# A change to a kernel

A Trainium2 kernel in raw Bass. Each change is traced through the code before it is run; then its result is given, and at the end why.

## The inputs

From the reference program:

~~~python
D_MODEL = 1024
BATCH = 1
SEQ = 256
DEPTH = 1
HEAD_DIM = 64
NSA_HEADS = 8
NSA_KV_GROUPS = 2
NSA_HPG = NSA_HEADS // NSA_KV_GROUPS
NSA_WIDTH = NSA_HEADS * HEAD_DIM
NSA_KV_COLS = NSA_KV_GROUPS * HEAD_DIM
FOX_HEADS = 8
FOX_WIDTH = FOX_HEADS * HEAD_DIM
CMP_BLOCK = 32
CMP_STRIDE = 16
CMP_HIDDEN = 256
SEL_BLOCK = 64
SEL_TOPN = 16
SEL_Q_BLOCK = 32
WINDOW = 512
Q_BLOCK = 128
N_EXPERTS = 32
TOP_K = 4
D_FF = D_MODEL
SWIGLU_LIMIT = 7.0
SWIGLU_ALPHA = 1.702
RMS_EPS = 1e-6
NEG_INF = -1e30
FORCED_SCORE = 1e9
S1 = NSA_WIDTH
S2 = S1 + 6 * NSA_KV_COLS
S3 = S2 + 3 * NSA_HEADS
S4 = S3 + 3 * FOX_WIDTH
S5 = S4 + FOX_HEADS
D_IN = S5 + 2 * D_MODEL
kernel_name = 'hybrid_nsa_fox_moe_block'
~~~

The reference program's inputs, by name, type and shape:

~~~text
x: float32 [1, 256, 1024]
g_attn: float32 [1, 1024]
w_in: float32 [1, 1024, 4896]
qn_nsa: float32 [1, 64]
kn_cmp: float32 [1, 64]
kn_sel: float32 [1, 64]
kn_win: float32 [1, 64]
pos_cmp_k: float32 [1, 32, 64]
w_ck1: float32 [1, 2048, 256]
b_ck1: float32 [1, 256]
w_ck2: float32 [1, 256, 64]
b_ck2: float32 [1, 64]
pos_cmp_v: float32 [1, 32, 64]
w_cv1: float32 [1, 2048, 256]
b_cv1: float32 [1, 256]
w_cv2: float32 [1, 256, 64]
b_cv2: float32 [1, 64]
b_nsa_gate: float32 [1, 24]
qn_fox: float32 [1, 64]
kn_fox: float32 [1, 64]
b_forget: float32 [1, 8]
w_up_nsa: float32 [1, 512, 1024]
w_up_fox: float32 [1, 512, 1024]
b_merge: float32 [1, 2048]
w_out: float32 [1, 1024, 1024]
g_mlp: float32 [1, 1024]
w_router: float32 [1, 1024, 32]
b_router: float32 [1, 32]
w_e_gate: float32 [1, 32, 1024, 1024]
b_e_gate: float32 [1, 32, 1024]
w_e_up: float32 [1, 32, 1024, 1024]
b_e_up: float32 [1, 32, 1024]
w_e_down: float32 [1, 32, 1024, 1024]
b_e_down: float32 [1, 32, 1024]
~~~

## The kernel

This version passes the check below. Parts that the changes do not touch are left out, as marked.

~~~python
import itertools
from contextlib import ExitStack
import concourse.bass as bass
from concourse import mybir
ALU = mybir.AluOpType
ACT = mybir.ActivationFunctionType
F32 = mybir.dt.float32
F32R = mybir.dt.float32r
I32 = mybir.dt.int32
AX = mybir.AxisListType
P = 128
T = 256
NT = T // P
D = 1024
KD = D // P
DH = 64
# ... lines 17 to 22 left out
E = 32
C = 64
# ... lines 25 to 32 left out
EX_SLOTS = len(EX_ORDER)
IN_HEADS = EX_SLOTS
STEPS = 4
# ... lines 36 to 42 left out
def build(nc, a, out):
    with ExitStack() as ctx:
        def sb(name, shape, dt=F32):
            return ctx.enter_context(nc.sbuf_tensor(name, shape, dt))
        def sem(name):
            return ctx.enter_context(nc.semaphore(name))
        banks = [ctx.enter_context(nc.psum_tensor(f"bank{i}", [P, 512], F32)) for i in range(4)]
        bank45 = ctx.enter_context(nc.psum_tensor("bank45", [P, 2, 512], F32))
        bank67 = ctx.enter_context(nc.psum_tensor("bank67", [P, 2, 512], F32))
        PJ = [banks[0], banks[1]]
        S = [banks[2], banks[3]]
        TB = [bank45[:, 0, :], bank45[:, 1, :]]
        OB = [bank67[:, 0, :], bank67[:, 1, :]]
# ... lines 56 to 63 left out
        with ExitStack() as parts:
            w_hi, w_lo = (parts.enter_context(nc.sbuf_tensor(n, [P, KD, 512], F32R)) for n in ("w_hi", "w_lo"))
            hT_hi, hT_lo = (parts.enter_context(nc.sbuf_tensor(n, [P, KD, T], F32R)) for n in ("hT_hi", "hT_lo"))
        ring = sb("ring", [P, EX_SLOTS, 4096])
        spare = sb("spare", [P, 2, 4096])
        x = sb("x", [P, NT, D])
        with ExitStack() as parts:
            oT_hi = parts.enter_context(nc.sbuf_tensor("oT_hi", [P, 4, 2, T], F32R))
        xn = sb("xn", [P, NT, D])
        rows = ring[:, 7, :]
        with ExitStack() as parts:
            oT_lo = parts.enter_context(nc.sbuf_tensor("oT_lo", [P, 4, 2, T], F32R))
        with ExitStack() as parts:
            parts.enter_context(nc.sbuf_tensor("expert_rows", [P, 1536], F32))
            bias_parts = parts.enter_context(nc.sbuf_tensor("bias_parts", [P, 2, 512], F32R))
        OT_PLACE = (0, 3, 1, 2)
        heads = sb("heads", [P, 7200])
        hT = heads[:, 4096:6144].rearrange("p (k t) -> p k t", t=T)
        e_bias = heads[:, 2048:3072].rearrange("p (m n) -> p m n", m=2)
        late = ring[:, 6, :]
        work = sb("work", [P, 2304])
# ... lines 85 to 89 left out
        ident = sb("ident", [P, P])
        causal = sb("causal", [P, T])
        upto = sb("upto", [P, P])
        before = upto
# ... lines 94 to 97 left out
        slot_no = sb("slot_no", [P, C])
        t_pos = sb("t_pos", [P, NT])
        small = sb("small", [P, 760])
        route = heads[:, 5632:5632 + (ROUNDS * E + 2 * STEPS) * 4]
# ... lines 102 to 104 left out
        e_sel = sb("e_sel", [P, 2, 2 * C], F32R)
# ... lines 106 to 124 left out
        mergeT = late[:, :].rearrange("p (c t) -> p c t", t=T)
        def feat(off, n):
            return heads[0:DE, off:off + n * T].rearrange("p (h t) -> p h t", t=T)
        qT = heads[:, 0:1024].rearrange("p (i t) -> p i t", t=T)
        ksT, kwT = heads[:, 1024:1280], heads[:, 1280:1536]
        fqT, fkT = feat(3072, HF), feat(5120, HF)
        yT_hi, yT_lo = hT_hi, hT_lo
        def hb(off, n=512):
            return heads[:, off:off + n]
        hflat_x = heads[:, 0:2048]
        ex_lead = [hflat_x[:, 512 * i:512 * i + 512].rearrange("p (k s) -> p k s", s=2 * C) for i in range(2)]
        ex_tail = hflat_x[:, 1024:1536].rearrange("p (k s) -> p k s", s=2 * C)
        e_g, e_sig, kept_0, e_h, e_y = (hb(2560 + 512 * i) for i in range(5))
# ... lines 138 to 144 stand in the diff
        sm = [work[:, 384 * i:384 * i + 384] for i in range(2)]
        pr = [work[:, 768 + 384 * i:1152 + 384 * i] for i in range(2)]
        prT = [work[:, 1536 + 384 * i:1920 + 384 * i] for i in range(2)]
        cur = [0]
        def sm_(n, shape=None, **kw):
            v = small[:, cur[0]:cur[0] + n]
            cur[0] += n
            assert cur[0] <= 760
            return v.rearrange(shape, **kw) if shape else v
# ... lines 154 to 159 left out
        sums = sm_(48, "p (n t) -> p n t", t=NT)
# ... lines 161 to 164 left out
        tot = sm_(8)
# ... lines 166 to 171 left out
        ck64 = late[0:NC, 3456:3456 + G * DH]
        ck_sq = late[0:NC, 3600:3728]
        vc16 = late[0:NC, 3728:3856]
        kcT = late[:, 3856:3856 + NC]
        spread = late[0:NC, 3904:3904 + P]
        brow = late[0:1, 1856:1856 + B_ALL]
# ... lines 178 to 183 stand in the diff
        comb = work[:, 448:512].rearrange("p (t e) -> p t e", t=NT)
        hot = work[:, 1536:1792].rearrange("p (t u s) -> p t u s", t=NT, u=2)
        hotw = work[:, 640:896].rearrange("p (t u s) -> p t u s", t=NT, u=2)
# ... lines 187 to 193 stand in the diff
            "vec_in", "small_in", "ebias_in", "bdown_in", "out_sent"))
        gain_rows_in, kv_lead_in, w_c2_in, w_r_in = map(sem, ("gain_rows_in", "kv_lead_in", "w_c2_in", "w_r_in"))
        gain_turned, gain_kept = sem("gain_turned"), sem("gain_kept")
        ring_in = [sem(f"ring_in{i}") for i in range(EX_SLOTS)] + [sem("in_heads")]
        spare_in = [sem(f"spare_in{i}") for i in range(2)]
        second_in, quarter_done = [sem(f"second_half_in{i}") for i in range(3)], sem("first_quarter_done")
# ... lines 200 to 224 left out
        squared, xn_ready, summed, lg_moved, lg_exp, comb_made = map(sem, ("squared", "xn_ready", "summed", "lg_moved", "lg_exp", "comb_made"))
        lg_done, sel_made, pos_done, route_made, comb_turned, combT_made = map(sem, (
            "lg_done", "sel_made", "pos_done", "route_made", "comb_turned", "combT_made"))
# ... lines 228 to 232 left out
        half_done = {m: sem(f"expert_{m}_half_done") for m in ("gate", "up", "down")}
        mat_done = {m: sem(f"expert_{m}_done") for m in ("gate", "up", "down")}
        g_made, sig_made, up_read, eh_made, eh_turned, ehT_made = map(sem, (
            "g_made", "sig_made", "up_read", "eh_made", "eh_turned", "ehT_made"))
        y_kept, spread_done, added, rows_added = map(sem, (
            "y_kept", "spread_done", "added", "rows_added"))
        last_in = [sem(f"last_down_{h}_second_half_in") for h in range(2)]
        last_down, last_spread, last_added = sem("last_down_half"), sem("last_spread"), sem("last_added")
        kept_in = sem("kept_row_in")
# ... lines 242 to 290 left out
        MERGE, UP, OUT, N_PIECES = N_SPLIT, N_SPLIT + 16, N_SPLIT + 16 + KD, N_SPLIT + 16 + 2 * KD
# ... lines 292 to 312 left out
        def split_piece(j):
# ... lines 314 to 325 left out
            kk = j - OUT
# ... lines 327 to 333 left out
        def wait_block(eng, name):
            s, v = arrives[name]
            eng.wait_ge(ring_in[s], v)
        BODY = [("gate", 0, 0), ("down", 0, 1), ("down", 1, 1), ("gate", 1, 0), ("up", 0, 0), ("up", 1, 0)]
        LAST_BODY = [("gate", 0, 0), ("gate", 1, 0), ("up", 0, 0), ("up", 1, 0), ("down", 0, 1), ("down", 1, 1)]
        HEAD = [("gate", 0), ("up", 0), ("gate", 1), ("up", 1)]
# ... lines 340 to 349 left out
        def col(ap, n):
            return ap.unsqueeze(2).to_broadcast([ap.shape[0], ap.shape[1], n])
        @block.sync
        def _(sp):
            for t in range(NT):
                sp.dma_start(x[:, t, :], a["x"][0, P * t:P * t + P, :]).then_inc(x_in[t], 16)
            def load(name, pieces):
                for u, (src, c0, w) in enumerate(pieces):
                    part = slice(DH * u, DH * u + DH) if name == "up_nsa" else slice(0, P)
                    sp.dma_start(view[name][part, :, c0:c0 + w], src).then_inc(ring_in[slot_of[name]], 16)
# ... lines 360 to 362 left out
            sp.dma_start(view["kv"][:, 4:8, :], w_in[:, 4:8, C_KV:C_KV + 512]).then_inc(ring_in[slot_of["kv"]], 16)
# ... lines 364 to 368 left out
            for r0, name in ((R_QN, "qn_nsa"), (R_KC, "kn_cmp"), (R_KS, "kn_sel"), (R_KW, "kn_win"),
                             (R_QF, "qn_fox"), (R_KF, "kn_fox")):
                n = G if r0 in (R_QN, R_KC, R_KS, R_KW) else 1
                sp.dma_start(vrow[r0:r0 + 1, 0:n * DH].rearrange("r (u d) -> r u d", u=n),
                             a[name].unsqueeze(1).to_broadcast([1, n, DH])).then_inc(vec_in, 16)
# ... lines 374 to 383 left out
            def source(m, h, e):
                src = a[ex_src[m]][0, bass.ds(e, 1)] if not isinstance(e, int) else a[ex_src[m]][0, e:e + 1]
                return src.rearrange("o (h p k) n -> h p (o k n)", h=2, p=P)[h]
            def load_half(m, h, e, place):
                s = EX_ORDER[place % EX_SLOTS]
                sp.dma_start(ring[:, s, :], source(m, h, e)).then_inc(ring_in[s], 16)
            def load_part(m, h, e, place, i):
                s = EX_ORDER[place % EX_SLOTS]
                part = slice(2048 * i, 2048 * i + 2048)
                sp.dma_start(ring[:, s, part], source(m, h, e)[:, part]).then_inc(ring_in[s], 16)
            def load_quarters(h):
                s = EX_ORDER[ex_place("down", h, STEPS - 1) % EX_SLOTS]
                for i in range(2):
                    part = slice(2048 * i, 2048 * i + 2048)
                    sp.dma_start(ring[:, s, part], source("down", h, E - 1)[:, part]).then_inc((ring_in[s], last_in[h])[i], 16)
# ... lines 399 to 405 left out
            def load_as_used(m, h, e, place):
                n = place - EX_SLOTS
                of, half = HEAD[n]
                user = ((half_done, mat_done)[half][of], 1)
# ... lines 410 to 412 left out
                sp.dma_start(ring[:, EX_ORDER[n], 2048:4096], source(m, h, e)[:, 2048:4096]).then_inc(second_in[n], 16)
            def load_spares():
                for h in range(2):
                    sp.dma_start(spare[:, h, :], source("gate", h, E - STEPS)).then_inc(spare_in[h], 16)
# ... lines 417 to 422 left out
            def expert_body(base, u, last=False, body=BODY):
# ... lines 424 to 430 left out
                freed_by = [(half_done["up"], prev), (mat_done["up"], prev), (half_done["gate"], now),
                            (half_done["down"], prev), (mat_done["down"], prev), (mat_done["gate"], now)]
                for i, (m, h, back) in enumerate(body):
                    if last and m == "gate":
                        continue
                    place = len(BODY) * u - 2 + i
                    first = isinstance(it, int) and it == 1
                    if first and m == "down":
                        if h == 0:
                            load_by_halves()
                        continue
                    if isinstance(it, int) and place - EX_SLOTS in range(len(second_in)):
                        load_as_used(m, h, e, place)
                        continue
                    if first and place < EX_SLOTS:
                        for user in ex_freed[place]:
                            sp.wait_ge(*user)
                    else:
# ... lines 449 to 455 stand in the diff
                if name == "up_nsa":
                    load_spares()
                    expert_head(0, 1)
                if name == "cv1":
                    sp.wait_ge(squared, NT)
                elif name == "out1":
                    sp.wait_ge(o_done, 2)
# ... lines 463 to 468 stand in the diff
                if name not in ("kv", "kw", "q"):
                    load(name, pieces)
                if name == "fq":
                    load_late()
                if name == "fv":
                    for q in range(4):
                        for m, bias in enumerate(("b_e_gate", "b_e_up")):
# ... lines 476 to 478 left out
            for u in range(1, STEPS):
                expert_body(0, u)
            with sp.Fori(STEPS, E - STEPS, STEPS) as base:
                for u in range(STEPS):
# ... lines 483 to 487 left out
            last_base = sp.snap(sp.to_reg(more + (E - STEPS)), min_val=E - STEPS, max_val=ROUNDS * E - STEPS)
            with sp.If(total > E):
                with sp.Fori(E - STEPS, last_base, STEPS) as base:
                    for u in range(STEPS):
                        expert_body(base, u)
            for u in range(STEPS):
                expert_body(last_base, u, u == 0, LAST_BODY if u == STEPS - 1 else BODY)
            sp.wait_ge(mat_done["up"], last_step)
# ... lines 496 to 510 left out
        def _(pool):
            n = [0]
            def step(ins):
                n[0] += 1
                ins.then_inc(pool_step, 1)
                pool.wait_ge(pool_step, n[0])
            nc.gpsimd.memset(vrow, 1.0).then_inc(vrow_set, 1)
            step(nc.gpsimd.memset(minus_half, -0.5))
            step(nc.gpsimd.memset(ident[:, :], 0.0))
            nc.gpsimd.affine_select(out=ident[:, :], in_=ident[:, :], compare_op=ALU.not_equal, fill=1.0,
# ... lines 521 to 524 left out
            step(nc.gpsimd.iota(causal[:, :], pattern=[[1, T]], base=0, channel_multiplier=0,
                                allow_small_or_imprecise_dtypes=True))
            nc.gpsimd.affine_select(out=causal[:, :], in_=causal[:, :], compare_op=ALU.is_ge, fill=NEG,
                                    base=P, pattern=[[-1, T]], channel_multiplier=1)
            nc.gpsimd.iota(t_pos[:, :], pattern=[[P, NT]], base=0, channel_multiplier=1,
                           allow_small_or_imprecise_dtypes=True)
            nc.gpsimd.iota(slot_no[:, :], pattern=[[1, C]], base=0, channel_multiplier=0,
                           allow_small_or_imprecise_dtypes=True)
            nc.gpsimd.iota(round_off[:, :], pattern=[[-C, ROUNDS]], base=-1, channel_multiplier=0,
# ... lines 534 to 544 left out
            def invert():
# ... lines 546 to 548 left out
                nc.gpsimd.tensor_tensor(r, r, minus_half[0:r.shape[0], 0:r.shape[1]], ALU.pow).then_inc(inv_made, 1)
# ... lines 550 to 584 left out
        def _(act):
            n = [0]
            def step(ins):
                n[0] += 1
                ins.then_inc(a_step, 1)
                act.wait_ge(a_step, n[0])
# ... lines 591 to 683 left out
            def keep_merge(c):
                act.wait_ge(merge_done, c + 1)
                nc.scalar.activation(mergeT[:, c, :], PJ[c % 2][:, 0:T], ACT.Tanh, scale=0.5,
# ... lines 687 to 697 left out
            def keep_high_o(mix):
                act.wait_ge(o_done, mix + 1)
                for j in range(2):
                    nc.scalar.activation(oT_hi[:, OT_PLACE[2 * mix + j]], OB[j].rearrange("p (k t) -> p k t", k=2),
                                         ACT.Copy).then_inc(oT_hi_made, 1)
            for i in range(PAIRS):
# ... lines 704 to 707 left out
                    act.wait_ge(s_max, m + 1)
                    nc.scalar.activation(sm[u][:, 0:P], sm[u][:, 0:P], ACT.Exp, scale=-1.0, bias=nmx[:, u, 0:1],
                                         accum_out=sums[:, m, 0:1])
                    nc.scalar.activation(sm[u][:, P:384], sm[u][:, P:384], ACT.Exp, scale=-1.0, bias=nmx[:, u, 1:2],
                                         accum_out=sums[:, m, 1:2]).then_inc(p_made, 1)
                keep_merge(EARLY + i)
# ... lines 714 to 720 stand in the diff
                act.wait_ge(y_made, c + 1)
                nc.scalar.activation(yT_hi[:, c, :], LIFT[c][:, 0:T], ACT.Copy).then_inc(yT_hi_made, 1)
            for kk in range(4, KD):
                act.wait_ge(out_used, kk - 3)
                keep_high(OUT + kk)
                if kk == 5:
# ... lines 727 to 739 left out
            def keep_hot(done, dst=hotT):
                act.wait_ge(hotw_turned, done)
                nc.scalar.activation(dst, bank45[:, 1, 0:T].rearrange("p (t q) -> p t q", t=NT), ACT.Copy).then_inc(hotT_made, 1)
# ... lines 743 to 745 left out
            def expert(it, first, ends=False):
                if not first:
                    keep_hot(it)
                    if not ends:
# ... lines 750 to 752 left out
                if ends:
# ... lines 754 to 758 left out
            for u in range(1, STEPS):
                expert(u, False)
            more = act.value_load(total_i[0:1, 2:3], min_val=0, max_val=ROUNDS * E - E)
            last_base = act.snap(act.to_reg(more + (E - STEPS)), min_val=E - STEPS, max_val=ROUNDS * E - STEPS)
            with act.Fori(STEPS, last_base, STEPS) as base:
                for u in range(STEPS):
                    expert(base + u, False)
            for u in range(STEPS):
                expert(last_base + u, False, u == STEPS - 1)
# ... lines 768 to 770 left out
            for i, (c, t, h) in enumerate(POOL_ADDS):
# ... lines 772 to 774 left out
        def _(dve):
            n = [0]
            def step(ins):
                n[0] += 1
                ins.then_inc(v_step, 1)
                dve.wait_ge(v_step, n[0])
# ... lines 781 to 788 left out
            def keep_hT_tile(gain_col, bank_list, base, t, js=(0, 1)):
                for j in js:
                    dve.wait_ge(xn_turned, base + 2 * t + j + 1)
                    nc.vector.tensor_tensor(hT[:, 4 * j:4 * j + 4, P * t:P * t + P],
                                            bank_list[2 * t + j][:, :].rearrange("p (k q) -> p k q", k=4),
                                            col(vcol[:, gain_col + 4 * j:gain_col + 4 * j + 4], P), ALU.mult).then_inc(hT_made, 1)
# ... lines 795 to 828 left out
            def head_scale(i, c0, n_heads, dst):
                dve.wait_ge(inv_made, n_inv[0])
                nc.vector.tensor_tensor(dst, PROJ[i][:, c0:c0 + n_heads * DH].rearrange("p (h d) -> p h d", d=DH),
                                        col(rrq[:, 0:n_heads], DH), ALU.mult).then_inc(proj_read_v, 1)
# ... lines 833 to 917 left out
            nc.vector.tensor_tensor(before[:, :], upto[:, :], ident[:, :], ALU.subtract).then_inc(order_made, 1)
            nc.vector.tensor_copy(b_router, OB[0][:, 32:64])
            nc.vector.tensor_copy(fk_tok[:, :, :, DH], OB[0][:, 0:16].rearrange("p (t h) -> p t h", t=NT)).then_inc(f_placed, 1)
# ... lines 921 to 959 left out
            nc.vector.tensor_tensor(c3, c3, col(csum, NC), ALU.subtract).then_inc(cs_max, 1)
# ... lines 961 to 970 left out
            nc.vector.tensor_tensor(c3, c3, col(csum, NC), ALU.mult).then_inc(cp_made, 1)
            keep_unit(9)
            dve.wait_ge(cp_turned, 1)
            nc.vector.tensor_copy(cpT, S[1][:, 0:T].rearrange("p (t q) -> p t q", t=NT)).then_inc(cpT_made, 1)
# ... lines 975 to 1023 left out
            def keep_low_y(c):
                dve.wait_ge(yT_hi_made, c + 1)
                nc.vector.tensor_tensor(yT_lo[:, c, :], LIFT[c][:, 0:T], yT_hi[:, c, :], ALU.subtract).then_inc(yT_lo_made, 1)
# ... lines 1027 to 1038 left out
            step(nc.vector.tensor_reduce(sel_cols[:, :, :], ident[:, :].rearrange("p (h q e) -> p h e q", h=2, q=2), AX.X, ALU.add))
            step(nc.vector.tensor_reduce(less_hi[:, :], ident[:, :].rearrange("p (h q e) -> p h q e", h=2, q=2)[:, :, 1, :],
                                         AX.XY, ALU.add))
            step(nc.vector.tensor_scalar(less_hi[:, :], less_hi[:, :], -1.0, None, ALU.mult))
            for e in range(2):
                last = nc.vector.tensor_copy(e_sel[:, e, :].rearrange("p (h s) -> p h s", h=2),
                                             sel_cols[:, :, e:e + 1].to_broadcast([P, 2, C]))
# ... lines 1046 to 1066 left out
            out_banks = [PJ[0], PJ[1], OB[0], OB[1]]
# ... lines 1068 to 1076 left out
            def choose(t):
# ... lines 1078 to 1081 left out
                fourth = top8[:, t, TOPK - 1:TOPK].to_broadcast([P, E])
                nc.vector.tensor_tensor(equal[:, t, :], logits[:, t, :], fourth, ALU.is_equal)
                step(nc.vector.tensor_tensor(above[:, t, :], logits[:, t, :], fourth, ALU.is_gt))
                step(nc.vector.tensor_reduce(tot[:, t:t + 1], above[:, t, :], AX.X, ALU.add))
                step(nc.vector.tensor_tensor_scan(count[:, t, :], in_tile[:, 0:E], equal[:, t, :], tot[:, t:t + 1], ALU.mult, ALU.add))
# ... lines 1087 to 1089 left out
            def place(t):
# ... lines 1091 to 1093 left out
                nc.vector.scalar_tensor_tensor(out=hot[:, t, :, :], in0=slot_no[:, :].unsqueeze(1).to_broadcast([P, 2, C]), scalar=1.0,
                                               in1=above[:, t, 0:2].unsqueeze(2).to_broadcast([P, 2, C]),
                                               op0=ALU.add, op1=ALU.is_equal).then_inc(hot_made, 1)
            def keep_first(half):
                for i in range(2):
                    dve.wait_ge(first_gathered, 2 * half + i + 1)
                    c = 4 * half + 2 * i
                    nc.vector.tensor_tensor((ex_lead[0], ex_tail)[half][:, 2 * i:2 * i + 2, :],
                                            FIRST_BANKS[2 * half + i][:, 0:2 * P].rearrange("p (k s) -> p k s", k=2),
                                            col(gain_m[:, c:c + 2], 2 * C), ALU.mult).then_inc(first_rows, 1)
# ... lines 1104 to 1107 left out
            dve.wait_ge(sel_made, 2)
            place(0)
            place(1)
            nc.vector.tensor_tensor(lg[:, :, :], logits, top8[:, :, 0:1].to_broadcast([P, NT, E]), ALU.subtract).then_inc(lg_moved, 1)
            dve.wait_ge(gain_in, 16)
            keep_first(0)
            dve.wait_ge(lg_exp, 1)
# ... lines 1115 to 1122 stand in the diff
            for t in range(NT):
                last = nc.vector.tensor_tensor(rt[:, :, :, t], above[:, t, :].unsqueeze(1).to_broadcast([P, ROUNDS, E]),
                                               col(round_off[:, :], E), ALU.add)
            for t in range(NT):
                last = nc.vector.tensor_copy(rt[:, :, :, 2 + t], comb[:, t, :].unsqueeze(1).to_broadcast([P, ROUNDS, E]))
            step(last)
            keep_first(1)
            dve.wait_ge(load_counted, 1)
            step(nc.vector.tensor_reduce(tot[:, 0:1], S[1][:, 0:E], AX.X, ALU.max))
            step(nc.vector.tensor_scalar(tot[:, 1:2], tot[:, 0:1], float(C), None, ALU.is_gt))
            for r in range(2, ROUNDS):
                step(nc.vector.scalar_tensor_tensor(out=tot[:, 1:2], in0=tot[:, 0:1], scalar=float(C * r), in1=tot[:, 1:2],
                                                    op0=ALU.is_gt, op1=ALU.add))
            step(nc.vector.tensor_scalar(tot[:, 2:3], tot[:, 1:2], float(E), float(E), ALU.mult, ALU.add))
            nc.vector.tensor_scalar(tot[:, 3:4], tot[:, 2:3], -1.0, None, ALU.add)
            step(nc.vector.tensor_scalar(tot[:, 4:5], tot[:, 2:3], -float(E), None, ALU.add))
            nc.vector.tensor_copy(total_i[:, :], tot[0:1, 2:5]).then_inc(route_made, 1)
            def expert(it, u, first, ends=False):
# ... lines 1141 to 1150 left out
                if not first and not ends:
# ... lines 1152 to 1160 left out
                for t in range(NT):
                    last = nc.vector.tensor_scalar(hotw[:, t, :, :], slot_no[:, :].unsqueeze(1).to_broadcast([P, 2, C]),
                                                   now[:, t:t + 1], now[:, 2 + t:3 + t], ALU.is_equal, ALU.mult)
                last.then_inc(hotw_made, 1)
                if not first and not ends:
# ... lines 1166 to 1168 left out
                if not first and not ends:
                    add_rows(it - 1)
                dve.wait_ge(mat_done["up"], it + 1)
                if ends:
                    dve.wait_ge(sig_made, it + 1)
                    for i in range(2):
                        rows_g, rows_s, up = (w.rearrange("q (p k) -> q p k", k=4)[:, :, 2 * i:2 * i + 2]
                                              for w in (e_g, e_sig, banks[2][:, :]))
                        step(nc.vector.tensor_scalar(up, up, LIMIT, -LIMIT, ALU.min, ALU.max))
                        step(nc.vector.scalar_tensor_tensor(out=rows_g, in0=up, scalar=1.0, in1=rows_g, op0=ALU.add, op1=ALU.mult))
# ... lines 1179 to 1189 left out
            def keep_hT(done):
                dve.wait_ge(eh_turned, done)
                nc.vector.tensor_copy(e_hT, bank45[:, 0, :].rearrange("p (k h s) -> p k h s", h=2, s=C)).then_inc(ehT_made, 1)
            def next_sel(it, u):
                e1 = (it + 1) & (E - 1)
                sel = sel_cols[:, :, e1:e1 + 1] if isinstance(e1, int) else sel_cols[:, :, bass.ds(e1, 1)]
                dve.wait_ge(half_done["up"], it)
                nc.vector.tensor_copy(e_sel[:, (u + 1) % 2, :].rearrange("p (h s) -> p h s", h=2),
                                      sel.to_broadcast([P, 2, C])).then_inc(sel_ready, 1)
            def keep_x(i, u):
# ... lines 1200 to 1204 left out
                nc.vector.tensor_tensor(dst, banks[0][:, :].rearrange("p (k s) -> p k s", s=2 * C),
                                        col(gain_m[:, c:c + 4], 2 * C), ALU.mult).then_inc(ex_made, 1)
            def add_rows(i):
                for j in range(4):
                    t, h = j // 2, j % 2
                    dve.wait_ge(spread_done, i * 4 + j + 1)
                    ins = nc.vector.tensor_tensor(x[:, t, 512 * h:512 * h + 512], x[:, t, 512 * h:512 * h + 512],
# ... lines 1212 to 1218 stand in the diff
            for u in range(1, STEPS):
                expert(u, u, False)
            more = dve.value_load(total_i[0:1, 2:3], min_val=0, max_val=ROUNDS * E - E)
            last_base = dve.snap(dve.to_reg(more + (E - STEPS)), min_val=E - STEPS, max_val=ROUNDS * E - STEPS)
            with dve.Fori(STEPS, last_base, STEPS) as base:
                for u in range(STEPS):
                    expert(base + u, u, False)
            for u in range(STEPS):
                expert(last_base + u, u, False, u == STEPS - 1)
            for i in range(2):
                dve.wait_ge(eh_turned, total + i)
                nc.vector.tensor_copy(last_hT[:, 2 * i:2 * i + 2], LAST_TURN[i][:, 256 * i:256 * i + 256].rearrange(
                    "p (k h s) -> p k h s", h=2, s=C)).then_inc(ehT_made, 1)
            add_rows(last_base + (STEPS - 2))
            dve.wait_ge(rows_added, (last_base + (STEPS - 1)) * 2)
            for c in range(2):
                for t in range(NT):
                    for h in range(2):
                        if (c, t, h) in POOL_ADDS:
                            continue
# ... lines 1239 to 1243 left out
        def _(pe):
            mm = nc.tensor.matmul
            def turn_rows(src, t, bank_list):
                for j in range(2):
                    for k in range(4):
                        c = P * (4 * j + k)
                        last = nc.tensor.transpose(bank_list[2 * t + j][:, P * k:P * k + P], src[:, t, c:c + P], ident[:, :])
                    last.then_inc(xn_turned, 1)
            pe.wait_ge(consts_made, 1)
            for _ in range(10):
                mm(OB[0][:, 0:P], ident[:, :], ident[:, :], start=True, stop=True)
            pe.wait_ge(gain_rows_in, 16)
            nc.tensor.transpose(TB[0][:, 0:KD], vrow[0:KD, :], ident[0:KD, 0:KD]).then_inc(gain_turned, 1)
# ... lines 1257 to 1260 left out
            for _ in range(6):
                mm(TB[1][:, 0:P], ident[:, :], ident[:, :], start=True, stop=True)
            def project(i, name, n, between={}):
# ... lines 1264 to 1268 left out
                b, q = i // 2, slice(P * t, P * t + P)
# ... lines 1270 to 1291 left out
            def rows_of(u):
                return slice(DH * u, DH * u + DH)
# ... lines 1294 to 1326 left out
            nc.tensor.transpose(TB[0][:, 0:R_ALL], vrow[:, :], ident[0:R_ALL, 0:R_ALL]).then_inc(vec_turned, 1)
# ... lines 1328 to 1353 left out
            nc.tensor.transpose(S[0][:, P:2 * P], hid_a, ident[:, :]).then_inc(hid_turned, 1)
# ... lines 1355 to 1359 left out
            mm(OB[0][:, 8:16], upto[:, :], fb[:, 1, :], start=False, stop=True).then_inc(f_summed, 1)
# ... lines 1361 to 1432 left out
            def scores(i):
                if i < 8:
# ... lines 1435 to 1439 left out
                    for u in range(2):
                        mm(S[u][:, P:384], qT[rows_of(u), i % 4, P:T], kT[rows_of(u), :], start=True, stop=True).then_inc(s_done, 1)
                    return
                for u in range(2):
# ... lines 1444 to 1446 left out
                    mm(S[u][:, P:384], fqT[:, h, P:T], fkT[:, h, :], start=True, stop=True).then_inc(s_done, 1)
# ... lines 1448 to 1524 left out
            for kk in range(4):
                pe.wait_ge(yT_lo_made, kk + 1)
                if kk == 0:
                    pe.wait_ge(yT_lo_made, 4)
                pe.wait_ge(*low_done(OUT + kk + 1))
                out_piece(kk, 0)
                out_piece(kk, 1).then_inc(out_used, 1)
            pe.wait_ge(yT_lo_made, KD)
            for kk in range(4, KD):
                pe.wait_ge(*low_done(OUT + kk + 1))
# ... lines 1535 to 1552 left out
            for kk in range(4, KD - 1):
                out_piece(kk, 1, (1,))
# ... lines 1555 to 1557 left out
            def first_bias(n=1, bank=banks[1]):
                for _ in range(n):
                    mm(bank[:, :], e_sel[:, 0, :], bias_parts[:, 0, :], start=True, stop=bank is not banks[1])
# ... lines 1561 to 1572 left out
            def keep_warm(n, bank=S[0]):
                for _ in range(n):
                    mm(bank[:, 0:P], ident[:, :], ones[:, :], start=True, stop=True)
# ... lines 1576 to 1581 left out
            keep_warm(2, OB[0])
            pe.wait_ge(sel_made, 2)
            mm(TB[1][:, 0:E], before[:, :], chosen[:, 1, :], start=False, stop=True).then_inc(pos_done, 1)
            def gather_first(half):
                for t in range(NT):
                    if half == 0:
                        pe.wait_ge(hot_made, t + 1)
                    for k in range(4):
                        c = P * (4 * half + k)
                        last = mm(FIRST_BANKS[2 * half + k // 2][:, P * (k % 2):P * (k % 2) + P], xn[:, t, c:c + P],
# ... lines 1592 to 1594 left out
            def gather(n, half, newest, bank=banks[0]):
                if newest:
                    pe.wait_ge(hot_made, n)
                for k in range(4):
                    c = P * (4 * half + k)
                    for t in range(NT):
                        last = mm(bank[:, P * k:P * k + P], xn[:, t, c:c + P], hot[:, t, :, :].rearrange("p u s -> p (u s)"),
                                  start=(t == 0), stop=(t == NT - 1))
                last.then_inc(gathered, 1)
            def product(m, h, bank, lhs, it, base, u, first=False, in_last=False, place=None):
                place = ex_place(m, h, u, first) if place is None else place
                if in_last and place in LEFT_OUT:
                    pe.wait_ge(spare_in[h], 16)
                    w = spare[:, h, :].rearrange("p (k n) -> p k n", k=4)
                else:
                    s, nth = EX_ORDER[place % EX_SLOTS], place // EX_SLOTS + 1 - (left_out(place) if in_last else 0)
                    pe.wait_ge(ring_in[s], n_in[s] + 16 * nth + base * (16 * fills // STEPS))
                    w = ring[:, s, :].rearrange("p (k n) -> p k n", k=4)
                if h == 0 and m != "down" and not (first and m == "gate"):
                    pe.wait_ge(sel_ready, it + 1)
                    mm(bank[:, :], e_sel[:, u % 2, :], bias_parts[:, (m == "up") * 1, :], start=True, stop=False)
                for k in range(4):
                    kk = 4 * h + k
                    if not first and isinstance(base, int) and k == 2 and place - EX_SLOTS in range(len(second_in)):
                        pe.wait_ge(second_in[place - EX_SLOTS], 16)
# ... lines 1620 to 1627 stand in the diff
                    if first and k == 1 and (m, h) != ("up", 1):
                        last.then_inc(quarter_done, 1)
                last.then_inc((half_done, mat_done)[h][m], 1)
# ... lines 1631 to 1637 stand in the diff
                    if not (isinstance(i, int) and i == 0):
                        pe.wait_ge(rows_added, i * 2)
                for h in range(2):
# ... lines 1641 to 1647 stand in the diff
                return lambda kk: (ex_lead[(u // 2) % 2][:, kk, c:c + C] if kk < 4 else ex_tail[:, kk - 4, c:c + C])
            def h_of(kk):
                return e_hT[:, kk % 4, kk // 4, :]
            def turn_hot(done):
                pe.wait_ge(hotw_made, done)
                for t in range(NT):
                    last = nc.tensor.transpose(bank45[:, 1, P * t:P * t + P], hotw[:, t, :, :].rearrange("p u s -> p (u s)"), ident[:, :])
                last.then_inc(hotw_turned, 1)
            def turn_h(done):
                pe.wait_ge(eh_made, done)
                for k in range(4):
                    last = nc.tensor.transpose(bank45[:, 0, P * k:P * k + P], e_h[:, P * k:P * k + P], ident[:, :])
                last.then_inc(eh_turned, 1)
            def first_expert():
                product("gate", 0, banks[1], x_of(0), 0, 0, 0, True)
                product("up", 0, banks[2], x_of(0), 0, 0, 0, True)
# ... lines 1664 to 1666 left out
                product("up", 1, banks[2], x_of(0), 0, 0, 0, True)
            def expert(base, u, in_last=False):
# ... lines 1669 to 1672 left out
                product("gate", 0, banks[1], x_of(u), it, base, u, False, in_last)
# ... lines 1674 to 1680 left out
                product("down", 0, banks[3], h_of, it - 1, base, u - 1, False, in_last)
                product("down", 1, banks[3], h_of, it - 1, base, u - 1, False, in_last)
                if u % 2 == 0:
                    pe.wait_ge(ex_made, it)
                product("gate", 1, banks[1], x_of(u), it, base, u, False, in_last)
                scatter(it - 1, 0, isinstance(it, int) and it == 3)
                product("up", 0, banks[2], x_of(u), it, base, u, False, in_last)
                scatter(it - 1, 1, isinstance(it, int) and it == 3)
                product("up", 1, banks[2], x_of(u), it, base, u, False, in_last)
# ... lines 1690 to 1696 stand in the diff
            mm(S[1][:, 0:E], ones[:, :], chosen[:, 1, :], start=False, stop=True).then_inc(load_counted, 1)
            first_expert()
            pe.wait_ge(route_made, 1)
            total = pe.value_load(total_i[0:1, 0:1], min_val=E, max_val=ROUNDS * E)
            last_step = pe.value_load(total_i[0:1, 1:2], min_val=E - 1, max_val=ROUNDS * E - 1)
            for u in range(1, STEPS):
                expert(0, u)
            more = pe.value_load(total_i[0:1, 2:3], min_val=0, max_val=ROUNDS * E - E)
            last_base = pe.snap(pe.to_reg(more + (E - STEPS)), min_val=E - STEPS, max_val=ROUNDS * E - STEPS)
            with pe.Fori(STEPS, last_base, STEPS) as base:
                for u in range(STEPS):
                    expert(base, u)
            for u in range(STEPS - 1):
                expert(last_base, u, True)
            u = STEPS - 1
            it = last_base + u
            def last_piece(i):
                m, h, back = LAST_BODY[i]
                bank, rows = {"gate": (banks[1], x_of(u)), "up": (banks[2], x_of(u)), "down": (banks[3], h_of)}[m]
                product(m, h, bank, rows, it - back if back else it, last_base, u - back, False, True, len(BODY) * u - 2 + i)
# ... lines 1717 to 1726 left out
            for i in range(2):
                pe.wait_ge(eh_made, total + i)
                for k in range(2 * i, 2 * i + 2):
                    last = nc.tensor.transpose(LAST_TURN[i][:, P * k:P * k + P], e_h[:, P * k:P * k + P], ident[:, :])
# ... lines 1731 to 1733 left out
            for h in range(2):
                place = ex_place("down", h, STEPS - 1)
                s, nth = EX_ORDER[place % EX_SLOTS], place // EX_SLOTS + 1 - left_out(place)
                w_last.append((s, n_in[s] + 16 * nth + last_base * (16 * fills // STEPS)))
            def last_product(h, k, c):
                w = ring[:, w_last[h][0], :].rearrange("p (k n) -> p k n", k=4)
                for half in range(2):
                    o = 512 * half + 256 * c
                    last = mm(LAST_DOWN[c][C * half:C * half + C, 256 * c:256 * c + 256], last_hT[:, k, h, :], w[:, k, o:o + 256],
                              start=(h == 0 and k == 0), stop=(h == 1 and k == 3))
                return last
            for h in range(2):
                pe.wait_ge(ring_in[w_last[h][0]], w_last[h][1])
# ... lines 1747 to 1762 left out
            for c in range(2):
# ... lines 1764 to 1766 left out
                for t in range(NT):
                    for h in range(2):
                        mm(LAST_BANKS[c][t][h][:, 256 * c:256 * c + 256], last_hotT[C * h:C * h + C, t, :], e_y[C * h:C * h + C, 256 * c:256 * c + 256],
# ... lines 1770 to 1789 left out
~~~

## The check

Each version is built for the chip and then run in the instruction-level simulator with its race detector on. The run must end, and the outputs must be finite and agree with the reference within bounds. A version can fail by a data race, a semaphore race, a deadlock, NaN or inf, wrong values, a read of memory that it has not written, or a refusal by the build. The simulator fills memory that was never written with NaN and refuses most reads of bytes that still belong to an earlier tile.

## Change 1, to the kernel above

~~~diff
--- before.py
+++ after.py
@@ -138,7 +138,8 @@
         kept_row = [kept_0, work[:, 1792:2304]]
         last_hT = hb(0).rearrange("p (k h s) -> p k h s", h=2, s=C)
         e_hT = hb(5120).rearrange("p (k h s) -> p k h s", h=2, s=C)
-        b_down = heads[0:E, 6176:7200]
+        b_down = heads[:, 6176:6432]
+        kept_row_2 = [[heads[:, 6432:6944]], [heads[:, 6944:7200], causal[:, :]]]
         bias_hi = oT_hi[:, 0:2].rearrange("p a b t -> p (a b t)").rearrange("p (m n) -> p m n", m=2)
         sq = [work[:, 512 * i:512 * i + 512] for i in range(2)]
         blk = [work[:, 1024 + 512 * i:1536 + 512 * i].rearrange("p (m g i) -> p m g i", m=16, g=G) for i in range(2)]
@@ -178,6 +179,7 @@
         cp = work[:, 1024:1280]
         cpT = work[:, 1280:1536].rearrange("p (t q) -> p t q", t=NT)
         tmp_up = work[:, 0:T]
+        comb_4 = work[:, 0:256].rearrange("p (t e) -> p t e", t=NT)
         equal = work[:, 256:320].rearrange("p (t e) -> p t e", t=NT)
         count = work[:, 320:384].rearrange("p (t e) -> p t e", t=NT)
         chosen = work[:, 384:448].rearrange("p (t e) -> p t e", t=NT)
@@ -187,7 +189,7 @@
         hotT = work[:, 896:1152].rearrange("p (t q) -> p t q", t=NT)
         last_hotT = work[:, 1152:1408].rearrange("p (t q) -> p t q", t=NT)
         by_pool = [hb(2560 + 256 * i, 256) for i in range(2)]
-        combT = work[0:E, 1152:1408].rearrange("p (t q) -> p t q", t=NT)
+        combT = work[:, 1152:1408].rearrange("p (t q) -> p t q", t=NT)
         logits = work[:, 1472:1536].rearrange("p (t e) -> p t e", t=NT)
         x_in = [sem(f"x_in{t}") for t in range(NT)]
         vec_in, small_in, ebias_in, bdown_in, out_sent = map(sem, (
@@ -449,7 +451,7 @@
                         sp.wait_ge(*freed_by[i])
                     if body is LAST_BODY and (m, h) == ("up", 1):
                         s = EX_ORDER[place % EX_SLOTS]
-                        sp.dma_start(ring[:, s, 0:1024 * 3], source(m, h, E - 1)[:, 0:1024 * 3]).then_inc(ring_in[s], 16)
+                        sp.dma_start(ring[:, s, 0:1024 * 2], source(m, h, E - 1)[:, 0:1024 * 2]).then_inc(ring_in[s], 16)
                     else:
                         load_half(m, h, e_before if back else e, place)
             for i, (name, pieces, k, n) in enumerate(BLOCKS):
@@ -463,6 +465,10 @@
                     for half in range(2):
                         o = 1024 * 3 + 512 * half
                         sp.dma_start(kept_row[half], source("up", 1, E - 1)[:, o:o + 512]).then_inc(kept_in, 16)
+                        for i, part in enumerate(kept_row_2[half]):
+                            n = part.shape[1]
+                            o = 1024 * 2 + 512 * half + n * i
+                            sp.dma_start(part, source("up", 1, E - 1)[:, o:o + n]).then_inc(kept_in, 16)
                 if name != "cv1" and in_ring.index(name) >= len(RING):
                     for user in freed[in_ring[in_ring.index(name) - len(RING)]]:
                         sp.wait_ge(*user)
@@ -714,7 +720,8 @@
                 keep_high(MERGE + EARLY + i + 3)
             keep_high(UP + 3)
             keep_high_o(1)
-            act.dma_start(b_down, a["b_e_down"][0]).then_inc(bdown_in, 16)
+            for q in range(4):
+                act.dma_start(b_down[E * q:E * q + E, :], a["b_e_down"][0][:, 256 * q:256 * q + 256]).then_inc(bdown_in, 16)
             for c in range(KD):
                 act.wait_ge(up_done, c + 1)
                 keep_high(UP + c + 4)
@@ -1115,8 +1122,9 @@
             step(nc.vector.tensor_tensor(comb, lg[:, :, :], chosen, ALU.mult))
             step(nc.vector.tensor_reduce(tot[:, 4:6], comb, AX.X, ALU.add))
             step(nc.vector.reciprocal(tot[:, 6:8], tot[:, 4:6]))
-            nc.vector.tensor_tensor(comb, comb, col(tot[:, 6:8], E), ALU.mult).then_inc(comb_made, 1)
-            dve.wait_ge(comb_made, 1)
+            step(nc.vector.tensor_tensor(comb, comb, col(tot[:, 6:8], E), ALU.mult))
+            nc.vector.tensor_copy(comb_4.rearrange("p t (q e) -> p t q e", q=4),
+                                  comb.unsqueeze(2).to_broadcast([P, NT, 4, E])).then_inc(comb_made, 1)
             steps = ROUNDS * E
             nc.vector.memset(route[:, steps * 4:], 0.0)
             rt = route[:, 0:steps * 4].rearrange("p (r e j) -> p r e j", r=ROUNDS, e=E)
@@ -1212,7 +1220,7 @@
                                                   bank67[:, j % 2, :], ALU.add)
                     ins.then_inc(added if t == 0 else rows_added, 1)
             dve.wait_ge(comb_turned, 1)
-            nc.vector.tensor_copy(combT, OB[1][0:E, 0:T].rearrange("p (t q) -> p t q", t=NT)).then_inc(combT_made, 1)
+            nc.vector.tensor_copy(combT, OB[1][:, 0:T].rearrange("p (t q) -> p t q", t=NT)).then_inc(combT_made, 1)
             expert(0, 0, True)
             dve.wait_ge(route_made, 1)
             total = dve.value_load(total_i[0:1, 0:1], min_val=E, max_val=ROUNDS * E)
@@ -1620,8 +1628,13 @@
                     if first and m == "gate":
                         pe.wait_ge(first_rows, kk // 2 + 1)
                     kept = in_last and u == STEPS - 1 and (m, kk) == ("up", KD - 1)
-                    if kept:
-                        pe.wait_ge(kept_in, 32)
+                    if in_last and u == STEPS - 1 and (m, kk) == ("up", KD - 2):
+                        pe.wait_ge(kept_in, 80)
+                        for half in range(2):
+                            for i, part in enumerate(kept_row_2[half]):
+                                n = part.shape[1]
+                                mm(bank[C * half:C * half + C, n * i:n * i + n], lhs(kk), part, start=False, stop=False)
+                        continue
                     for half in range(2):
                         last = mm(bank[C * half:C * half + C, :], lhs(kk), kept_row[half] if kept else w[:, k, 512 * half:512 * half + 512],
                                   start=(kk == 0 and m == "down"), stop=(kk == KD - 1))
@@ -1631,7 +1644,7 @@
             def scatter(i, t, biases=False):
                 if biases and t == 0:
                     pe.wait_ge(combT_made, 1)
-                    pe.wait_ge(bdown_in, 16)
+                    pe.wait_ge(bdown_in, 64)
                 if t == 0:
                     pe.wait_ge(y_kept, i + 1)
                     pe.wait_ge(hotT_made, i + 1)
@@ -1641,7 +1654,9 @@
                     if t == 1:
                         pe.wait_ge(added, i * 2 + h + 1)
                     if biases:
-                        mm(bank67[:, h, :], combT[:, t, :], b_down[:, 512 * h:512 * h + 512], start=True, stop=False)
+                        for i in range(2):
+                            rows_q = slice(E * (2 * h + i), E * (2 * h + i) + E)
+                            mm(bank67[:, h, 256 * i:256 * i + 256], combT[rows_q, t, :], b_down[rows_q, :], start=(i == 0), stop=False)
                     mm(bank67[:, h, :], hotT[C * h:C * h + C, t, :], e_y[C * h:C * h + C, :], start=not biases, stop=True).then_inc(spread_done, 1)
             def x_of(u):
                 c = C * (u % 2)
@@ -1690,7 +1705,7 @@
             def turn_weights():
                 pe.wait_ge(comb_made, 1)
                 for t in range(NT):
-                    last = nc.tensor.transpose(OB[1][0:E, P * t:P * t + P], comb[:, t, :], ident[:, :])
+                    last = nc.tensor.transpose(OB[1][:, P * t:P * t + P], comb_4[:, t, :], ident[:, :])
                 last.then_inc(comb_turned, 1)
             pe.wait_ge(xn_ready, 1)
             gather_first(0)
~~~

### Trace

**1. Hunks in order.**
- `b_down` becomes `heads[:, 6176:6432]`. New `kept_row_2` covers `heads` 6432:6944 and 6944:7200, plus `causal`.
- `comb_4 = work[:, 0:256]` is new.
- `combT` widens from 32 to 128 partitions at work 1152:1408.
- The last "up" half-1 ring load shrinks from 3072 to 2048 columns.
- Three more sync DMAs increment `kept_in`.
- The bias load becomes four ACT DMAs on `bdown_in`.
- DVE copies `comb` four times into `comb_4`; `comb_made` moves to that copy, and a DVE wait becomes a `step`.
- The `combT` copy widens.
- `product` gains a branch for kk = 6 with a `kept_in` wait of 80.
- `scatter` waits for `bdown_in` 64, and its bias matmul becomes two, in `for i in range(2)`.
- `turn_weights` transposes `comb_4`.

**2. Do the new places fit?** `b_down` takes 256 columns. The first `kept_row_2` list is one piece of 512 columns, 6432 to 6944. The second is 256 columns, 6944 to 7200, plus the 256 of `causal`. Nothing passes 7200, the width of `heads`, and no new allocation is made.

**3. When are the kept pieces written?** `fkT` sits at 5120 onward in `heads`, and `causal` belongs to the score masks. The DMAs follow `elif name == "out1": sp.wait_ge(o_done, 2)`, which needs the outputs of both mixes, and those need the scores and masks before them. The ACT bias loads come after `keep_high_o(1)`, which waits `o_done` 2 as well. Later users of `causal` could only be in lines left out; none is printed.

**4. Does the kept count agree?** The two old DMAs give 32 and the three new ones 48, so 80 in all. The wait asks for the full 80, so every piece has landed, in line with the Trainium skill's page on DMA: only the full increment means the data is there. The wait sits at kk = 6, and kk = 7 follows on the same queue, so the old kept row is covered too.

**5. Is the kk = 6 product right?** `source` flattens (k n), so k = 2 starts at 2048, which matches `o = 1024 * 2 + 512 * half + n * i`. Half 0 has n = 512, i = 0. Half 1 has n = 256, with outputs 0:256 and 256:512. Each uses `start=False` into the open group. The `continue` skips the ordinary matmul, and the ring columns 2048 onward of that load are no longer read by kk = 6 or kk = 7. `last` is set again at kk = 7 and takes the increment. `product` has no parameter named `i`, so its inner loop harms nothing.

**6. Is the sync loop's `i` harmed?** `for i, part in enumerate(...)` rebinds the BLOCKS index. The printed remainder of that pass uses `name`, `pieces`, `q` and `m`, and the next pass sets `i` anew. Any use of `i` inside the lines left out cannot be checked.

**7. Weights and transposes.** `comb` is finished by `step`, then copied to `[P, NT, 4, E]`, 128 columns per t. The later reads of `comb` by the `rt` copies follow that `step`, so the removed wait is replaced. PE waits `comb_made` 1 before reading `comb_4`. The transpose output `OB[1][:, P*t:P*t+P]` is 128 by 128, and row 32q+e holds expert e for each q. `combT` copies all of it. Whether another live tensor sits in work 0:256 depends partly on lines left out.

**8. Bias arithmetic.** Quarter q of `b_down` is on partitions 32q, and h, i select q = 2h+i, giving columns 512h+256i. That is the right slice. Start partitions 0, 32, 64, 96 are legal row tiles. For i = 0, `start=True` clears the bits of the whole bank; for i = 1, `start=False` on columns 256:512 finds clear bits and overwrites; the `hotT` matmul then adds. The values are right. `bdown_in` reaches 4 × 16 = 64.

**9. Two row tiles, one bank.** The pair i = 0, 1 writes one bank from different 32-row tiles. The Trainium skill's PSUM page says different row tiles of one tiling mode may not write one bank at the same time. Nothing printed separates the two matmuls, so this is a hazard on the chip. Whether the simulator flags it is not shown.

**10. What does `i` mean after the bias loop?** The function is `scatter(i, t, biases=False)`, and the new loop is `for i in range(2)` inside `for h in range(2)`. In Python it rebinds the parameter. Biases are on at `it == 3`, so the call is `scatter(2, t, True)`.
- t = 0: the waits on `y_kept`, `hotT_made` and `rows_added` precede the loops, with i = 2. They are intact. After h = 0, `i` is 1, but t = 0 has no wait inside the loop.
- t = 1, h = 0: `pe.wait_ge(added, i * 2 + h + 1)` is 5, as before. The bias loop then leaves i = 1.
- t = 1, h = 1: the wait becomes 1·2+1+1 = 4, where 2·2+1+1 = 6 was needed.

**11. Is 4 enough by some other path?** `add_rows` puts one increment on `added` for each h at t = 0, so experts 0 and 1 give 4, and expert 2 gives 5 (h = 0) and 6 (h = 1). At 4, nothing says that DVE's sixth add, which reads `bank67[:, 1, :]`, has finished. The wait just before it, 5, covers only the add of h = 0, which DVE issues ahead of the h = 1 add. Between `scatter(2, 0)` and `scatter(2, 1)` stands only `product("up", 0, ...)`, with waits on its ring slot, `sel_ready` and possibly `second_in`. The ring and `second_in` are DMA counts. `next_sel` needs only `half_done["up"]` and copies `e_sel`; its place in the DVE stream is left out. `rows_added` is not waited again until the next expert.

**12. Consequence.** PE may write `bank67[:, 1, :]` with the t = 1 bias (start=True) while DVE still reads the t = 0 result from the same bytes. The Trainium skill states that engines run unordered unless a semaphore joins them, and that a PE write beside a DVE read on one bank and quadrant is a collision. The lost order is a fact of the wait value, whatever the timing, so a race detector sees it.

**13. Weighing.** The rebound `i` comes first: an unordered write and read in `bank67` at expert 2, t = 1, h = 1. If the read happens to lose, values would also be wrong, but the race should be reported before that. The row-tile pair of step 9 points to the same class, earlier in order and less certain to be checked. The forecast is a data race.

Verdict before the run: it fails with a data race (chance of passing: 6 in 100).

### Result

The version failed with a data race.

~~~text
PsumBankConflict: PSUM bank conflict (core 0): PE WRITE(bank67) and the earlier PE WRITE(bank67) both use PSUM bank 6, partitions 0-31, and nothing orders them: the earlier instruction is PE instruction #1601 and engine PE is only synchronized with PE instructions through #1592. PSUM collision: two Tensor Engine matmuls from different row tiles (stationary operands at SBUF partitions 0 and 32, tiling mode 32x128) write the same PSUM bank quadrant (partitions 0-127 and 0-127) without ordering. The PE array runs different row tiles of one tiling mode concurrently; on trn2 this is NRT error 1004 (PSUM_COLLISION) at 4 or more fp32 columns per matmul and silently wrong sums at 1-2 columns.
Prior Instruction I-4836 :  PE Matmult wait:S[rows_added]>=4 out=[dt.float32@bank67_set:[[1024, 128], [1, 256]]] in=[dt.float32@heads_set+6176:[[7200, 32], [1, 256]], dt.float32@work_set+1152:[[2304, 32], [1, 128]]] start_tensor_calc=True stop_tensor_calc=False tile_size=(32, 128) tile_position=(0, 0) 
Current Instruction I-4837 :  PE Matmult out=[dt.float32@bank67_set+256:[[1024, 128], [1, 256]]] in=[dt.float32@heads_set+236576:[[7200, 32], [1, 256]], dt.float32@work_set+74880:[[2304, 32], [1, 128]]] start_tensor_calc=False stop_tensor_calc=False tile_size=(32, 128) tile_position=(32, 0) 
~~~

## Trying a fix

Step 9 found it: I-4836 at tile position (0, 0) and I-4837 at (32, 0) write bank67's bank 6 with only queue order between them. The repair tried here makes I-4837 wait for I-4836's completion. Step 10's rebound `i` is mended too, as is step 6's.

~~~diff
--- before.py
+++ after.py
@@ -242,4 +242,5 @@
         last_down, last_spread, last_added = sem("last_down_half"), sem("last_spread"), sem("last_added")
         kept_in = sem("kept_row_in")
+        bias_laid = sem("bias_laid")
         spread_copied, pool_added = sem("last_spread_copied"), sem("last_added_by_pool")
         def gain_of(r):
@@ -466,7 +467,7 @@
                         o = 1024 * 3 + 512 * half
                         sp.dma_start(kept_row[half], source("up", 1, E - 1)[:, o:o + 512]).then_inc(kept_in, 16)
-                        for i, part in enumerate(kept_row_2[half]):
+                        for piece, part in enumerate(kept_row_2[half]):
                             n = part.shape[1]
-                            o = 1024 * 2 + 512 * half + n * i
+                            o = 1024 * 2 + 512 * half + n * piece
                             sp.dma_start(part, source("up", 1, E - 1)[:, o:o + n]).then_inc(kept_in, 16)
                 if name != "cv1" and in_ring.index(name) >= len(RING):
@@ -1655,7 +1656,11 @@
                         pe.wait_ge(added, i * 2 + h + 1)
                     if biases:
-                        for i in range(2):
-                            rows_q = slice(E * (2 * h + i), E * (2 * h + i) + E)
-                            mm(bank67[:, h, 256 * i:256 * i + 256], combT[rows_q, t, :], b_down[rows_q, :], start=(i == 0), stop=False)
+                        for q in range(2):
+                            rows_q = slice(E * (2 * h + q), E * (2 * h + q) + E)
+                            if q == 1:
+                                pe.wait_ge(bias_laid, 2 * t + h + 1)
+                            laid = mm(bank67[:, h, 256 * q:256 * q + 256], combT[rows_q, t, :], b_down[rows_q, :], start=(q == 0), stop=False)
+                            if q == 0:
+                                laid.then_inc(bias_laid, 1)
                     mm(bank67[:, h, :], hotT[C * h:C * h + C, t, :], e_y[C * h:C * h + C, :], start=not biases, stop=True).then_inc(spread_done, 1)
             def x_of(u):
~~~

The first bias matmul of each bank raises `bias_laid` on completion, and the second waits for it; the counts 1 to 4 follow the order of t and h, so no wait is unreachable. With `i` intact, the wait on `added` is 6 again at t = 1, h = 1. One more semaphore is used. What remains at risk is later code not yet run, chiefly the kept pieces at kk = 6 and readers of `causal` or `work` in left-out lines. Chance of passing: 82 in 100.

The patched version passed the check.

The run confirms that ordering each pair through `bias_laid` removes the reported conflict, and that the rest passes the check; the patched version was not run on a chip. The patch cures the fault and keeps the four-block bias load. It gives up the overlap of the two bias matmuls in each bank. The renamings of `i` in `scatter` and the sync loop were not run alone, so no run proves either needed; for the one in `scatter`, the wait value counted in step 10 is the only evidence.

## Why change 1 failed

The rule is in the Trainium skill's PSUM page: different row tiles of one tiling mode may not write one bank and quadrant at once. Disjoint columns do not help, and software must supply the order. Before the change a single bias matmul per h, with its operands at partition 0, filled the whole bank, so no such pair existed. The fault is real on trn2: the page gives error 1004 at 4 or more fp32 columns per matmul, and these have 256.

The trace in hindsight. The outcome was right but its leading cause was not the reported one. Step 9 decided the matter and holds; it left open whether the simulator checks row tiles, and the message closes that doubt.

Step 13 is false in its ranking: "The rebound `i` comes first" puts that fault ahead of the row-tile pair, though the same step calls the pair "earlier in order". The reported pair is at t = 0, h = 0, before t = 1, h = 1, and the simulator does check it.

The other fault, the rebound `i` of step 10, recounts correctly: the wait falls from 6 to 4. No run shows a race from it. The inner loop of the patched version runs over `q`, so that fault is absent there.

Steps 3, 6, 7 and 11 rested partly on left-out lines.

To carry over. When a matmul is split over partition blocks of its operands, check whether the pieces become different row tiles of one tiling mode writing the same PSUM bank and quadrant with no wait between, even at disjoint columns.
